# A change to a kernel

A Trainium2 kernel in Tile. Each change is traced through the code before it is run; then its result is given, and at the end why.

## The inputs

From the reference program:

~~~python
D_MODEL = 2048
BATCH = 1
SEQ = 256
DEPTH = 2
CHUNK = 64
Q_BLOCK = 128
N_MIXERS = 2
N_ATTN_LAYERS = (DEPTH + 1) // 2
N_GDN_LAYERS = DEPTH // 2
RMS_EPS = 1e-6
DIFF_HEADS = D_MODEL // 256
DIFF_HEAD_DIM = 128
DIFF_QK_DIM = 2 * DIFF_HEADS * DIFF_HEAD_DIM
DIFF_V_DIM = DIFF_HEADS * 2 * DIFF_HEAD_DIM
LAMBDA_STD = 0.1
GDN_HEAD_DIM = 128
GDN_QK_HEADS = D_MODEL // 128
GDN_V_HEADS = 2 * GDN_QK_HEADS
GDN_REPEAT = GDN_V_HEADS // GDN_QK_HEADS
GDN_KEY_DIM = GDN_QK_HEADS * GDN_HEAD_DIM
GDN_VALUE_DIM = GDN_V_HEADS * GDN_HEAD_DIM
GDN_CONV = 4
GDN_IN_DIM = 2 * GDN_KEY_DIM + 2 * GDN_VALUE_DIM + 2 * GDN_V_HEADS
D_FF = ((8 * D_MODEL // 3 + 127) // 128) * 128
FFN_CONV = 3
kernel_name = 'hybrid_diffattn_gdn_convffn'
_drawn_inputs = setup_inputs
def setup_inputs(seed: int = 0) -> dict:
    key = jax.random.key(seed)
    ks = jax.random.split(key, 24)
    f32 = jnp.float32
    def nrm(k, shape, scale):
        return jax.random.normal(k, shape, dtype=f32) * scale
    def gain(k, shape):
        return 1.0 + 0.02 * jax.random.normal(k, shape, dtype=f32)
    na, nb = N_ATTN_LAYERS, N_GDN_LAYERS
    dt = jnp.exp(jax.random.uniform(ks[16], (nb, GDN_V_HEADS), dtype=f32,
                                    minval=math.log(0.001), maxval=math.log(0.1)))
    return {
        'x': nrm(ks[0], (BATCH, SEQ, D_MODEL), 1.0),
        'mixer_norm': gain(ks[1], (DEPTH, D_MODEL)),
        'ffn_norm': gain(ks[2], (DEPTH, D_MODEL)),
        'diff_w_qkv': nrm(ks[3], (na, D_MODEL, 2 * DIFF_QK_DIM + DIFF_V_DIM), D_MODEL ** -0.5),
        'diff_q_norm': gain(ks[4], (na, DIFF_HEAD_DIM)),
        'diff_k_norm': gain(ks[5], (na, DIFF_HEAD_DIM)),
        'diff_lambda_q1': nrm(ks[6], (na, DIFF_HEAD_DIM), LAMBDA_STD),
        'diff_lambda_k1': nrm(ks[7], (na, DIFF_HEAD_DIM), LAMBDA_STD),
        'diff_lambda_q2': nrm(ks[8], (na, DIFF_HEAD_DIM), LAMBDA_STD),
        'diff_lambda_k2': nrm(ks[9], (na, DIFF_HEAD_DIM), LAMBDA_STD),
        'diff_subln': gain(ks[10], (na, 2 * DIFF_HEAD_DIM)),
        'diff_w_o': nrm(ks[11], (na, DIFF_V_DIM, D_MODEL), DIFF_V_DIM ** -0.5),
        'gdn_w_in': nrm(ks[12], (nb, D_MODEL, GDN_IN_DIM), D_MODEL ** -0.5),
        'gdn_conv_w': nrm(ks[13], (nb, GDN_CONV, 2 * GDN_KEY_DIM + GDN_VALUE_DIM), GDN_CONV ** -0.5),
        'gdn_A_log': jnp.log(jax.random.uniform(ks[14], (nb, GDN_V_HEADS), dtype=f32, minval=1.0, maxval=16.0)),
        'gdn_dt_bias': dt + jnp.log(-jnp.expm1(-dt)),
        'gdn_norm': gain(ks[15], (nb, GDN_HEAD_DIM)),
        'gdn_w_out': nrm(ks[17], (nb, GDN_VALUE_DIM, D_MODEL), GDN_VALUE_DIM ** -0.5),
        'ffn_w_up': nrm(ks[18], (DEPTH, D_MODEL, 2 * D_FF), D_MODEL ** -0.5),
        'ffn_conv_w': nrm(ks[19], (DEPTH, FFN_CONV, 2 * D_FF), FFN_CONV ** -0.5),
        'ffn_conv_b': nrm(ks[20], (DEPTH, 2 * D_FF), 0.02),
        'ffn_w_down': nrm(ks[21], (DEPTH, D_FF, D_MODEL), D_FF ** -0.5),
    }
def setup_inputs(seed=0):
    import zlib
    import numpy as np
    out = dict(_drawn_inputs(seed))
    spreads = {}
    factors = {'ffn_norm': 3.095,
     'diff_q_norm': 3.875,
     'diff_k_norm': 3.379,
     'diff_subln': 3.268,
     'gdn_norm': 6.932,
     'ffn_conv_b': 3.174}
    for name, (base, spread) in spreads.items():
        noise = np.random.default_rng([zlib.crc32(name.encode()), seed]).standard_normal(out[name].shape)
        drawn = base * np.exp(spread * noise) if base else spread * noise
        out[name] = __import__('jax').numpy.asarray(drawn.astype(out[name].dtype))
    for name, factor in factors.items():
        out[name] = (out[name] * factor).astype(out[name].dtype)
    return out
~~~

## The kernel

This version passes the check below. Parts that the changes do not touch are left out, as marked.

~~~python
import math
from collections import deque
from contextlib import ExitStack
import concourse.bass as bass
import concourse.tile as tile
from concourse import mybir
F32 = mybir.dt.float32
F32R = mybir.dt.float32r
AF = mybir.ActivationFunctionType
ALU = mybir.AluOpType
AX = mybir.AxisListType
PSUM = bass.MemoryType.PSUM
DATA = mybir.DependencyInfo(mybir.DependencyClass.Sync, mybir.DependencyReason.DATA)
P = 128
T = 256
D = 2048
KD = D // P
EPS = 1e-6
CK = 4
WARM = 18
LNEXP = "natural_log_exp_and_others"
class Trunk:
    def __init__(self, ctx, tc):
        self.tc, self.nc = tc, tc.nc
        nc = self.nc
        self.bg = deque()
        self.cp = ctx.enter_context(tc.tile_pool(name="cp", bufs=1))
        self.wp = ctx.enter_context(tc.tile_pool(name="wp", bufs=2))
        self.sp = ctx.enter_context(tc.tile_pool(name="sp", bufs=2))
        self.dps = ctx.enter_context(tc.tile_pool(name="dps", bufs=2, space=PSUM))
        self.dr = ctx.enter_context(tc.tile_pool(name="dr", bufs=1, space=bass.MemoryType.DRAM))
        self.mps = ctx.enter_context(tc.tile_pool(name="mps", bufs=4, space=PSUM))
        self.ones = self.cp.tile([P, P], F32, tag="ones", name="ones")
        nc.vector.memset(self.ones, 1.0)
        self.eps = self.cp.tile([P, 1], F32, tag="eps", name="eps")
        nc.vector.memset(self.eps, EPS)
        self.x = self.cp.tile([P, KD, T], F32, tag="x", name="x")
        self.hs = self.cp.tile([P, KD * 2 * T], F32R, tag="h", name="h")
        self.h = self.rows(self.hs, KD)
        self.onesr = self.cp.tile([P, P], F32R, tag="onesr", name="onesr")
        nc.vector.tensor_copy(self.onesr, self.ones)
        self.squares = []
        self.ss = None
        self.stat = False
        nc.scalar.preload_act_table_set(LNEXP)
    def rows(self, t, n):
        return [t[:, k * 2 * T:(k + 1) * 2 * T].rearrange("p (i t) -> p i t", i=2) for k in range(n)]
    def mp(self):
        return self.mps.tile([P, 512], F32, tag="mp", name="mp")
    def spawn(self, gen):
        self.bg.append(gen)
    def tick(self):
        for g in list(self.bg):
            if next(g, self) is self:
                self.bg.remove(g)
    def weights(self, ap):
        nc = self.nc
        nk, n = ap.shape[1:]
        def tile_(tag, dt, bufs):
            t = self.wp.tile([P, CK * T], dt, tag=tag, name=tag, bufs=bufs)
            return t[:, :nk * n].rearrange("p (k n) -> p k n", n=n)
        raw, hi, lo = tile_("raw", F32, 4), tile_("whi", F32R, 4), tile_("wlo", F32R, 4)
        self.loaded = nc.sync.dma_start(raw, ap)
        self.cast = nc.scalar.copy(hi, raw)
        nc.vector.tensor_tensor(lo, raw, hi.bitcast(F32), ALU.subtract)
        return hi, lo
    def chunks(self, kt, ck, first=0):
        c = [(k, min(ck, kt - k)) for k in range(0, kt, ck)]
        return [(0, first), (first, c[0][1] - first)] + c[1:] if first else c
    def banks(self):
        return self.dps.tile([P, 2, 2 * T], F32, tag="ps", name="ps")
    def dense(self, w, kt, acts, tiles=2, lead=0, wide=True):
        nc = self.nc
        ps = self.banks()
        n = 2 * T if wide else T
        for k0, nk in self.chunks(kt, CK, lead):
            hi, lo = self.weights(w[:, k0:k0 + nk, :])
            steps = [(k, c) for k in range(nk) for c in range(tiles)]
            if k0 + nk == kt:
                steps = [(k, c) for c in range(tiles) for k in range(nk)]
            for k, c in steps:
                a = acts(k0 + k)
                first, last = k0 + k == 0, k0 + k == kt - 1
                s = slice(c * P, (c + 1) * P)
                nc.tensor.matmul(ps[:, c, :n], hi[:, k, s], self.turns(a[:, :n // T, :]), start=first, stop=False)
                nc.tensor.matmul(ps[:, c, :T], lo[:, k, s], self.turns(a[:, :1, :]), start=False, stop=last and wide)
                if not wide:
                    nc.tensor.matmul(ps[:, c, :T], hi[:, k, s], self.turns(a[:, 1:, :]), start=False, stop=last)
            self.tick()
        return ps
    def turns(self, a):
        return a.rearrange("p i (q j) -> p i j q", q=2)
    def halves(self, ps):
        return [ps[:, :, i * T:(i + 1) * T].rearrange("p c (j q) -> p c q j", q=2) for i in range(2)]
    def merge(self, ps, u, pool=None, scaled=True):
        nc = self.nc
        n = u.shape[1]
        main, small = self.halves(ps[:, :n])
        v = "p c (q j) -> p c q j"
        if pool is None:
            r = self.rstd.rearrange("p (q j) -> p q j", q=2).unsqueeze(1).to_broadcast([P, n, 2, P])
            nc.vector.tensor_tensor(u.rearrange(v, q=2), main, r, ALU.mult)
            return
        t = pool.tile([P, 2, T], F32, tag="mt", name="mt", bufs=2)[:, :n]
# ... lines 105 to 108 left out
    def scale(self, u):
        self.nc.vector.tensor_tensor(u, u, self.rstd.unsqueeze(1).to_broadcast([P, u.shape[1], T]), ALU.mult)
    def dense_tok(self, w, kt, acts):
        nc = self.nc
        ps = self.banks()
        for k0, nk in self.chunks(kt, CK // 2):
            hi, lo = self.weights(w[:, k0:k0 + nk, :])
            for k in range(nk):
                a = acts(k0 + k)
                first, last = k0 + k == 0, k0 + k == kt - 1
                for c in range(2):
                    ah, al = (a[:, i, c * P:(c + 1) * P] for i in range(2))
                    wh, wl = self.turns(hi[:, k:k + 1, :]), self.turns(lo[:, k:k + 1, :])
                    nc.tensor.matmul(ps[:, c, :], ah, wh, start=first, stop=False)
                    nc.tensor.matmul(ps[:, c, :], ah, wl, start=False, stop=False)
                    nc.tensor.matmul(ps[:, c, :], al, wh, start=False, stop=last)
            self.tick()
        return ps
    def h_acts(self, k):
        return self.h[k]
    def norm_tile(self, k, gcol):
        nc = self.nc
        xt = self.x[:, k, :]
        hi, lo = self.h[k][:, 0, :], self.h[k][:, 1, :]
        nc.scalar.mul(hi, xt, gcol)
        nc.vector.scalar_tensor_tensor(lo, xt, gcol, hi.bitcast(F32), ALU.mult, ALU.subtract)
        self.squares.append(k)
    def add_squares(self):
        nc = self.nc
        for k in self.squares:
            if self.ss is None:
                self.ss = self.sp.tile([P, T], F32, tag="ss", name="ss", bufs=1)
                nc.scalar.square(self.ss, self.x[:, k, :])
                continue
            sq = self.sp.tile([P, T], F32, tag="sq", name="sq", bufs=2)
            nc.scalar.square(sq, self.x[:, k, :])
            nc.vector.tensor_tensor(self.ss, self.ss, sq, ALU.add)
        self.squares = []
    def first_squares(self, pool):
        nc = self.nc
        s2 = pool.tile([P, 2, T], F32, tag="s2", name="s2")
        for k in range(0, KD, 2):
            q2 = s2 if k == 0 else pool.tile([P, 2, T], F32, tag="sq", name="q2", bufs=2)
# ... lines 152 to 157 left out
        self.ss = self.sp.tile([P, T], F32, tag="ss", name="ss", bufs=1)
        nc.vector.tensor_tensor(self.ss, s2[:, 0, :], s2[:, 1, :], ALU.add)
        self.squares = []
    def norm_stat(self, wait=1, pool=None):
        nc = self.nc
        r = self.sp.tile([P, T + 2], F32, tag="rstd", name="rstd", bufs=1)
        self.rstd, self.rstdc = r[:, :T], r[:, T:]
        for _ in range(wait):
            yield
        if pool is not None:
            yield from self.first_squares(pool)
        self.add_squares()
        yield
        self.add_squares()
        ss, self.ss = self.ss, None
        ps = self.mp()
        nc.tensor.matmul(ps[:, :T], self.ones, ss, start=True, stop=True)
        for c in range(2):
            last = nc.tensor.matmul(
                ps[:, T + c:T + c + 1], ss[:, c * P:(c + 1) * P], self.ones[:, :1], start=True, stop=True)
        m = self.sp.tile([P, T + 2], F32, tag="sq", name="ms", bufs=2)
        nc.vector.tensor_scalar(m, ps[:, :T + 2], 1.0 / D, EPS, ALU.mult, ALU.add)
        with self.lnexp(last):
            self.root = nc.scalar.activation(r, m, AF.Ln)
            nc.scalar.activation(r, r, AF.Exp, scale=-0.5)
        nc.vector.tensor_tensor(m, m, r, ALU.mult)
        nc.vector.tensor_tensor(m, m, r, ALU.mult)
        nc.vector.tensor_scalar(m, m, -0.5, 1.5, ALU.mult, ALU.add)
        nc.vector.tensor_tensor(r, r, m, ALU.mult)
        self.stat = True
    def lnexp(self, inst):
        p = self.nc.scalar.preload_act_table_set(LNEXP)
        self.tc.add_manual_dep(p.ins, inst.ins.name, DATA)
        return self.tc.issue_after(p.ins)
    def conv(self, out, u, taps, bias):
        nc = self.nc
        n = len(taps)
        if bias is None:
            nc.scalar.mul(out, u, taps[n - 1])
        else:
            nc.scalar.activation(out, u, AF.Identity, bias=bias, scale=taps[n - 1])
        for j in range(1, n):
            nc.vector.scalar_tensor_tensor(
                out[:, j:], u[:, :T - j], taps[n - 1 - j], out[:, j:], ALU.mult, ALU.add)
    def rsqrt(self, out, ps, n):
        nc = self.nc
        nc.scalar.activation(out, ps, AF.Ln, bias=self.eps, scale=1.0 / n)
        nc.scalar.activation(out, out, AF.Exp, scale=-0.5)
    def split(self, out, a):
        self.nc.scalar.copy(out[:, 0], a)
        self.nc.vector.tensor_tensor(out[:, 1], a, out[:, 0].bitcast(F32), ALU.subtract)
    def total(self, out, parts):
        n = len(parts)
        for i, p in enumerate(parts):
            for j in range(2):
                last = self.nc.tensor.matmul(out, self.onesr, self.pairs(p[:, j]), start=i + j == 0, stop=i + j == n)
        return last
    def pairs(self, a):
        return a.rearrange("p c t -> p t c") if len(a.shape) == 3 else a.rearrange("p (c t) -> p t c", c=2)
    def apart(self, ps):
        return ps.rearrange("p (t c) -> p c t", c=2)
    def add_x(self, k, n, ps, wide=True):
        x = self.x[:, k:k + n, :].rearrange("p c (q j) -> p c q j", q=2)
        for part in self.halves(ps)[:1 + wide]:
            self.nc.vector.tensor_tensor(x, part, x, ALU.add)
    def add_out(self, blk, ps, done, wide=True):
        self.add_x(2 * blk, 2, ps, wide)
        if done:
            for c in range(2):
                done(2 * blk + c)
            self.add_squares()
    def project(self, w, kt, acts, done, final=False):
        n = KD // 2
        for b in range(n):
            ps = self.dense(w[b], kt, acts)
            if b < n - final:
                self.add_out(b, ps, done)
                continue
            for c in range(2):
                k = 2 * b + c
                self.add_x(k, 1, ps[:, c:c + 1])
                done(k)
    def ffn(self, w_up, w_down, nj, cols_ap, done, final=False):
        nc = self.nc
        self.spawn(self.norm_stat())
        with self.tc.tile_pool(name="fp", bufs=1) as fp:
            cols = fp.tile([P, 8 * nj + 64], F32, tag="fcols", name="fcols")[:, :8 * nj]
            cols = cols.rearrange("p (t h j) -> p t h j", t=4, h=2)
            nc.scalar.dma_start(cols, cols_ap)
            acts = []
            rows = self.rows(fp.tile([P, nj * 2 * T], F32R, tag="ac", name="ac"), nj)
            for j in range(nj):
                ps = self.dense(w_up[j], KD, self.h_acts)
                c = []
                u = fp.tile([P, 2, T], F32, tag="u", name="u", bufs=2)
                self.merge(ps, u, fp)
                for half in range(2):
                    o = fp.tile([P, T], F32, tag=f"cv{half}", name="cv", bufs=2)
                    c4 = [cols[:, t, half, j:j + 1] for t in range(4)]
                    self.conv(o, u[:, half, :], c4[:3], c4[3])
                    c.append(o)
                nc.scalar.activation(c[1], c[1], AF.Silu)
                a = c[0]
                nc.vector.tensor_tensor(a, c[0], c[1], ALU.mult)
                ac = rows[j]
                self.split(ac, a)
                acts.append(ac)
            self.project(w_down, nj, lambda k: acts[k], done, final)
    def attention(self, w_qk, w_v, w_o, nh, dist_ap, ident_ap, qg, kg, lvec, sub, start, done, lambda_init):
        nc, mp = self.nc, self.mp
        with self.tc.tile_pool(name="at", bufs=1) as at:
            self.spawn(self.norm_stat(4, at))
            qgs = at.tile([P, 1], F32, tag="qgs", name="qgs")
            subs = at.tile([P, 2], F32, tag="subs", name="subs")
            lp = at.tile([P, 2], F32, tag="lp", name="lp")
            nlam = at.tile([P, 1], F32, tag="nlam", name="nlam")
            dist = at.tile([P, 384], F32, tag="dist", name="dist")
            ident = at.tile([P, P], F32, tag="ident", name="ident")
            rng = [slice(0, P), slice(P, 384)]
            def prepare():
                for _ in range(5):
                    yield
                with self.tc.issue_after(self.loaded.ins):
                    nc.sync.dma_start(dist, dist_ap)
                    nc.sync.dma_start(ident, ident_ap)
                nc.vector.tensor_scalar(qgs, qg, P ** -0.5, None, ALU.mult)
                nc.vector.tensor_scalar(subs, sub, 1.0 - lambda_init, None, ALU.mult)
                for i in range(2):
                    nc.vector.tensor_tensor(
                        lp[:, i:i + 1], lvec[:, 2 * i:2 * i + 1], lvec[:, 2 * i + 1:2 * i + 2], ALU.mult)
                yield
                pl = mp()
                nc.tensor.matmul(pl[:, :2], self.ones, lp, start=True, stop=True)
                nc.scalar.activation(lp, pl[:, :2], AF.Exp)
                nc.vector.tensor_scalar(nlam, lp[:, 1:2], lp[:, 0:1], -lambda_init, ALU.subtract, ALU.add)
            self.spawn(prepare())
            def squares(r):
                sq = at.tile([P, 2, T], F32, tag="sq", name="sq", bufs=2)
                nc.scalar.square(sq, r)
                sp = at.tile([P, 2, 2, T], F32R, tag="sqp", name="sqp", bufs=3)
                self.split(sp, sq)
                return sp
            def normed(ps, gain):
                r = at.tile([P, 2, T], F32, tag="qkr", name="qkr", bufs=3)
                self.merge(ps, r, at, False)
                qn = at.tile([P, 2, T], F32, tag="qkn", name="qkn", bufs=4)
                def finish():
                    self.scale(r)
                    return squares(r)
                sq = finish() if self.stat else None
                def go(sq):
                    while not self.stat:
                        yield
                    sq = sq or finish()
                    yield
                    pn = mp()
                    self.total(pn, [sq])
                    ri = at.tile([P, 2, T], F32, tag="ri", name="ri", bufs=2)
                    self.rsqrt(ri, self.apart(pn), P)
                    nc.vector.scalar_tensor_tensor(qn, r, gain, ri, ALU.mult, ALU.mult)
                return qn, go(sq)
            def weigh(h, qn, kn, go, aT):
                yield from go
                yield
                slope = 2.0 ** (-8.0 * (h + 1) / nh)
                l = at.tile([P, 2, 2], F32, tag="l", name="l", bufs=2)
                pr = []
                for s in range(2):
                    sc = mp()
                    nc.tensor.matmul(sc[:, rng[0]], qn[:, s, :P], kn[:, s, :P], start=True, stop=True)
                    nc.tensor.matmul(sc[:, rng[1]], qn[:, s, P:], kn[:, s, :], start=True, stop=True)
                    t = at.tile([P, 384], F32, tag="sc", name="sc", bufs=4)
                    nc.vector.scalar_tensor_tensor(t, dist, -slope, sc[:, :384], ALU.mult, ALU.add)
                    nm = at.tile([P, 2], F32, tag="nm", name="nm", bufs=4)
                    for c in range(2):
                        nc.vector.tensor_reduce(nm[:, c:c + 1], t[:, rng[c]], AX.X, ALU.max, negate=True)
                        nc.scalar.activation(t[:, rng[c]], t[:, rng[c]], AF.Exp, bias=nm[:, c:c + 1],
                                             accum_out=l[:, s, c:c + 1])
                    pr.append(t)
                nc.vector.reciprocal(l, l)
                nc.vector.tensor_scalar(l[:, 1, :], l[:, 1, :], nlam, None, ALU.mult)
                for c in range(2):
                    a, b = pr[0][:, rng[c]], pr[1][:, rng[c]]
                    nc.vector.tensor_scalar(a, a, l[:, 0, c:c + 1], None, ALU.mult)
                    nc.vector.scalar_tensor_tensor(a, b, l[:, 1, c:c + 1], a, ALU.mult, ALU.add)
                yield
                yield
                pt = mp()
                for i in range(3):
                    nc.tensor.transpose(pt[:, i * P:(i + 1) * P], pr[0][:, i * P:(i + 1) * P], ident)
                nc.vector.tensor_copy(aT, pt[:, :384])
            outs = []
            def values(h, v, aT):
                yield
                po = mp()
                for e in range(2):
                    o = po[:, e * T:(e + 1) * T]
                    es = slice(e * P, (e + 1) * P)
                    nc.tensor.matmul(o, v[:, 0, es], aT[:, :T], start=True, stop=False)
                    nc.tensor.matmul(o[:, P:], v[:, 1, es], aT[:, T:], start=False, stop=True)
                sq = squares(po.rearrange("p (e t) -> p e t", e=2))
                yield
                pn = mp()
                self.total(pn[:, :T], [sq[:, :, e, :] for e in range(2)])
                ri = at.tile([P, 2, T], F32, tag="ri", name="ori", bufs=2)
                self.rsqrt(ri[:, 0, :].rearrange("p (c t) -> p c t", c=2), self.apart(pn[:, :T]), 2 * P)
                for e in range(2):
                    on = at.tile([P, T], F32, tag="on", name="on", bufs=2)
                    nc.vector.scalar_tensor_tensor(
                        on, po[:, e * T:(e + 1) * T], subs[:, e:e + 1], ri[:, 0, :], ALU.mult, ALU.mult)
                    ac = at.tile([P, 2, T], F32R, tag=f"ac{h}_{e}", name="ac")
                    self.split(ac, on)
                    outs.append(ac)
            aTs = []
            for h in range(nh):
                acts, lead = (self.h_acts, 0) if h else (start, 1)
                qn, go = normed(self.dense(w_qk[h], KD, acts, lead=lead), qgs)
                self.spawn(go)
                kn, go = normed(self.dense(w_qk[nh + h], KD, self.h_acts), kg)
                aT = at.tile([P, 384], F32, tag=f"aT{h}", name="aT")
                self.spawn(weigh(h, qn, kn, go, aT))
                aTs.append(aT)
            for h in range(0, nh, 2):
                pv = self.dense_tok(w_v[h // 2], KD, self.h_acts)
                v = at.tile([P, 2, 2 * T], F32, tag="v", name="v", bufs=2)
                for c in range(2):
                    nc.scalar.mul(v[:, c, :], pv[:, c, :], self.rstdc[:, c:c + 1])
                for i in range(2):
                    self.spawn(values(h + i, v[:, :, i * T:(i + 1) * T], aTs[h + i]))
            self.project(w_o, 2 * nh, lambda k: self.await_(outs, k), done)
    def await_(self, items, k):
        while len(items) <= k:
            self.tick()
        return items[k]
    def gdn(self, w_gate, w_in, w_z, w_out, nb, hb, gate_ap, const_ap, conv_col, ng, done):
        nc, tc, mp = self.nc, self.tc, self.mp
        nq = nb * hb
        nv = 2 * nq
        gh = min(2, hb)
        gv = 2 * gh
        with tc.tile_pool(name="gd", bufs=1) as gd:
            self.spawn(self.norm_stat())
            con = gd.tile([P, T], F32, tag="con", name="con")
            nc.sync.dma_start(con, const_ap[:, :T])
            ident, mask = con[:, :P], con[:, P:]
            early = gd.tile([P, 2 * T], F32, tag="qs", name="early", bufs=2)
            nc.sync.dma_start(early[:, :P], const_ap[:, T:])
            gp = gd.tile([P, 2, nv], F32, tag="gp", name="gp")
            nc.sync.dma_start(gp, gate_ap)
            TTs, Tas = [], []
            for i in range(2):
                TTs.append(gd.tile([P, 2 * gv, P], F32, tag=f"TT{i}", name="TT"))
                Tas.append(gd.tile([P, 2 * gv, 64], F32, tag=f"Ta{i}", name="Ta"))
                nc.gpsimd.memset(TTs[i], 0.0)
                nc.gpsimd.memset(Tas[i][:64], 0.0)
            quad = [slice(32 * s, 32 * s + 32) for s in range(4)]
            flat = "p i c -> p (i c)"
            gates = {}
            def lin(ps):
                u = gd.tile([P, 2, T], F32, tag="u", name="u", bufs=1)
                self.merge(ps, u)
                return u
            def convs(u, tiles):
                c = gd.tile([P, 2, T], F32, tag="cv", name="cv", bufs=4)
                for i in range(2):
                    self.conv(c[:, i, :], u[:, i, :], [conv_col(t, tiles[i]) for t in range(4)], None)
                nc.scalar.activation(c, c, AF.Silu)
                return c
            def keys(hq, c, cc, b0, res):
                sq = gd.tile([P, 2, T], F32, tag="qs", name="qs", bufs=2)
                nc.scalar.square(sq, c)
                sp = gd.tile([P, 2, 2, T], F32R, tag="qp", name="qp", bufs=1)
                self.split(sp, sq)
                def fetch():
                    d = gd.tile([P, 2, 384], F32, tag="lt", name="lt", bufs=hb)
                    nc.sync.dma_start(d, gates["rows"][2 * hq:2 * hq + 2, :].unsqueeze(0).to_broadcast([P, 2, 384]))
                    return d
                d = fetch() if "rows" in gates else None
                yield
                yield
                while "rows" not in gates:
                    yield
                if d is None:
                    d = fetch()
                    yield
                    yield
                gc = gates["col"]
                dv = d[:, :, :T].rearrange("p v (t c) -> p v t c", t=2)
                m4 = mask.unsqueeze(1).unsqueeze(1).to_broadcast([P, 2, 2, P])
# ... lines 447 to 458 left out
                for r in (k, q):
                    p = mp()
                    nc.tensor.matmul(p[:, :P], k[:, P:], r[:, P:], start=True, stop=True)
                    nc.tensor.matmul(p[:, P:384], k[:, :P], r, start=True, stop=True)
                    prods.append(p)
                lt = d
                qkt = gd.tile([P, 2, 384], F32, tag="qkt", name="qkt", bufs=hb)
# ... lines 466 to 476 left out
            def invert(cc, lqs, inv):
                while len(lqs) < 2 * hb:
                    yield
                x = gd.tile([P, 32, 32], F32, tag="s4", name="X", bufs=3)
                nc.vector.transpose(x.rearrange(flat), cc.rearrange(flat))
                t = gd.tile([P, 32, 32], F32, tag="s4", name="Ti", bufs=3)
                nc.vector.tensor_scalar(t, x, -1.0, None, ALU.mult)
                nc.vector.memset(t.rearrange(flat)[:, ::33], 1.0)
                for j in range(1, 31):
                    m = 31 - j
                    tmp = gd.tile([P, T], F32, tag="tmp", name="tmp", bufs=1)
# ... lines 488 to 494 left out
                ttc = gd.tile([P, 32, 32], F32, tag="s4", name="ttc", bufs=3)
                nc.vector.transpose(ttc.rearrange("p m i -> p i m"), t)
                tcc = gd.tile([P, 32, 32], F32, tag="s4", name="tcc", bufs=3)
                nc.vector.transpose(tcc.rearrange("p m c -> p c m"), t.rearrange("p i c -> p c i"))
                inv += [ttc, tcc]
            def levels(TT, Ta, lts, ttc, tcc, m0):
# ... lines 501 to 503 left out
                def small(n):
                    return mp()[:, :nm * n].rearrange("p (m c) -> p m c", m=nm)
# ... lines 506 to 514 left out
                pc = gd.tile([P, 2 * gv, 32], F32, tag="pc", name="pc", bufs=2)
# ... lines 516 to 538 left out
            def to_tokens(c, vt, g, ready):
                yield
                yield
                p = mp()
                for t in range(2):
                    for i in range(2):
                        nc.tensor.transpose(p[:, (2 * t + i) * P:(2 * t + i + 1) * P], c[:, i, t * P:(t + 1) * P], ident)
                nc.scalar.copy(vt[:, :, g:g + 2, :], p.rearrange("p (t v c) -> p t v c", t=2, v=2))
                ready.append(g)
            def group(gi, gr, lqs, inv, vt, ready, zts, acts):
# ... lines 549 to 558 left out
                yield
                def prod(terms):
                    p = mp().rearrange("p (v c) -> p v c", c=P)
                    for v in range(n):
                        for i, (l, r) in enumerate(terms):
                            nc.tensor.matmul(p[:, v, :], l(v), r[:, v, :], start=i == 0, stop=i == len(terms) - 1)
                    return p[:, :n, :]
                w0 = gd.tile([P, gv, P], F32, tag="w0", name="w0", bufs=1)
# ... lines 567 to 575 left out
                s = gd.tile([P, 2, gv], F32, tag="os", name="os", bufs=2)
                os = []
                for t in range(2):
# ... lines 579 to 584 left out
                    sq = gd.tile([P, gv, P], F32, tag="qs", name="osq", bufs=2)
# ... lines 586 to 602 left out
                for v0 in range(0, n, 2):
# ... lines 604 to 608 left out
                    oc = gd.tile([P, 2, 2, T], F32R, tag="oc", name="oc", bufs=hb)
# ... lines 610 to 613 left out
                    acts += [oc[:, i] for i in range(2)]
            def out(b, acts):
                for blk in range(KD // 2):
                    ps = self.dense(w_out[b * (KD // 2) + blk], 2 * hb, lambda k: self.await_(acts, k), wide=False)
                    self.add_out(blk, ps, done if b == nb - 1 else None, False)
            pg = self.dense(w_gate, KD, self.h_acts, tiles=1, wide=False)
            self.spawn(self.gates(gd, pg, nv, gp, ident, early, gates))
            pend = None
            for b in range(nb):
                heads = range(b * hb, (b + 1) * hb)
                cc = gd.tile([P, 32, 32], F32, tag="s4", name="Cc", bufs=3)
# ... lines 625 to 628 left out
                for op, i in plan + [("v", i) for i in range(1, hb)]:
# ... lines 630 to 635 left out
                    elif op == "z":
                        gr = groups[i]
                        zt = zts[i] = gd.tile([P, 2, gv, P], F32, tag="vz", name="zt", bufs=4)
# ... lines 639 to 642 left out
                    else:
                        gi = i // gh
                        gr = groups[gi]
                        if i == gr[0]:
                            vt = gd.tile([P, 2, gv, P], F32, tag="vz", name="vt", bufs=4)
# ... lines 648 to 650 left out
                        c = convs(lin(self.dense(w_in[hq * 2 + 1], KD, self.h_acts, wide=False)),
                                  (2 * nq + 2 * hq, 2 * nq + 2 * hq + 1))
                        self.spawn(to_tokens(c, vt, 2 * (i - gr[0]), ready))
                if pend:
                    out(*pend)
                pend = (b, acts)
            out(*pend)
    def gates(self, gd, pg, nv, gp, ident, early, res):
        nc, mp = self.nc, self.mp
        triu, rows = early[:, :P], early[:nv, P:]
        t0 = gd.tile([P, 4, 2, 64], F32, tag="vz", name="gt0", bufs=4)
        t1 = gd.tile([P, 4, 2, 64], F32, tag="vz", name="gt1", bufs=4)
        y, e, s, r, q = [t[:, :, :2 * nv] for t in (t0[:, 0], t0[:, 1], t0[:, 2], t0[:, 3], t1[:, 0])]
        w = t1[:, 1:3].rearrange("p a t c -> p a (t c)")
        lin = gd.tile([P, T], F32, tag="tmp", name="glin", bufs=1)
# ... lines 666 to 670 left out
        for t in range(2):
            nc.vector.tensor_scalar(y[:, t, :nv], pt[:, t, :nv], -1.0, None, ALU.mult)
            nc.vector.tensor_tensor(y[:, t, nv:], pt[:, t, nv:], gp[:, 1, :], ALU.add)
        nc.vector.scalar_tensor_tensor(e, y, -1.0, y, ALU.mult, ALU.min)
        nc.scalar.activation(e, e, AF.Exp)
        nc.vector.tensor_scalar(r, e, 2.0, None, ALU.add)
        nc.vector.reciprocal(r, r)
        nc.vector.tensor_tensor(s, e, r, ALU.mult)
        nc.vector.tensor_tensor(r, s, s, ALU.mult)
        nc.vector.tensor_scalar(q, r, 1.0 / 15, None, ALU.mult)
        for k in range(13, 1, -2):
            nc.vector.scalar_tensor_tensor(q, q, 1.0 / k, r, ALU.add, ALU.mult)
        nc.vector.scalar_tensor_tensor(q, q, 1.0, s, ALU.add, ALU.mult)
        nc.vector.tensor_scalar(y, y, 0.0, None, ALU.max)
        nc.vector.scalar_tensor_tensor(q, q, 2.0, y, ALU.mult, ALU.add)
        a = gd.tile([P, nv], F32, tag="ga", name="ga")
# ... lines 687 to 694 left out
        pc = mp()[:, :2 * nv].rearrange("p (t h) -> p t h", t=2)
        nc.tensor.matmul(pc[:, 0, :], triu, w[:, 0, :nv], start=True, stop=True)
        nc.tensor.matmul(pc[:, 1, :], triu, w[:, 1, :nv], start=True, stop=False)
        nc.tensor.matmul(pc[:, 1, :], self.ones, w[:, 0, :nv], start=False, stop=True)
        col = gd.tile([P, 2, nv], F32, tag="gc", name="gc")
        nc.vector.scalar_tensor_tensor(col, pc, -1.0, q[:, :, :nv], ALU.mult, ALU.subtract)
        pr = mp()[:, :T]
        nc.tensor.matmul(pr[:, :P], w[:, 0, :], triu, start=True, stop=True)
        nc.tensor.matmul(pr[:, P:], w[:, 0, :], self.ones, start=True, stop=False)
        nc.tensor.matmul(pr[:, P:], w[:, 1, :], triu, start=False, stop=True)
        nc.scalar.copy(rows[:, P:], pr[:nv])
        nc.scalar.copy(rows[:, :P], pr[:nv, P:])
        res["rows"] = self.dr.tile([nv, 384], F32, tag="grow", name="grow")
        nc.sync.dma_start(res["rows"], rows)
        res["col"] = col
NH = 8
NJ = 43
NQ = 16
NB, HB = 4, 4
NV = 2 * NQ
def _tiles(a):
    return a.reshape(-1, P).T
def _layout(inputs):
    import numpy as np
    f = np.float32
    x = {k: np.asarray(v) for k, v in inputs.items()}
    col = [
        _tiles(x["mixer_norm"].reshape(-1)), _tiles(x["ffn_norm"].reshape(-1)),
        _tiles(x["diff_q_norm"][0]), _tiles(x["diff_k_norm"][0]),
        _tiles(x["diff_lambda_q1"][0]), _tiles(x["diff_lambda_k1"][0]),
        _tiles(x["diff_lambda_q2"][0]), _tiles(x["diff_lambda_k2"][0]),
        _tiles(x["diff_subln"][0]), _tiles(x["gdn_norm"][0]),
        _tiles(x["gdn_conv_w"].reshape(-1)),
    ]
    def blocks(w, kt, starts):
        w = w.reshape(kt, P, -1)
        return np.stack([np.concatenate([w[:, :, a:a + n] for a, n in s], 2) for s in starts]).transpose(0, 2, 1, 3)
    def pairs(n):
        return [[(T * i, T)] for i in range(n)]
    kd, vd, ff = NQ * P, NV * P, NJ * P
# ... lines 735 to 738 left out
    gz = [[(2 * kd + vd + h * T, 2 * T)] for h in range(0, NQ, 2)]
    go = x["gdn_w_out"][0].reshape(NB, 2 * HB, P, D // T, T).transpose(0, 3, 2, 1, 4)
    up = [[(j * P, P), (ff + j * P, P)] for j in range(NJ)]
    q, k = np.arange(P)[:, None], np.arange(T)[None]
    dist = []
    for t, n in ((0, P), (1, T)):
        d = np.abs(q + t * P - k[:, :n]).astype(f)
        d[k[:, :n] // 64 > (q + t * P) // 64] = 1e30
        dist.append(d)
    i = np.arange(P)
    later = i[None] >= i[:, None]
    m = np.where(later, f(0), f(-1e30))
    const = [np.eye(P), m, later]
    fcols = [
        np.concatenate([_tiles(x["ffn_conv_w"][i].reshape(-1)), _tiles(x["ffn_conv_b"][i])], 1).reshape(P, 4, 2, NJ)
        for i in range(2)]
    def turned(w):
        return w.reshape(*w.shape[:-1], T, 2).swapaxes(-1, -2).reshape(w.shape)
    out = {
        "x": x["x"][0].T.reshape(KD, P, T).transpose(1, 0, 2),
        "cols": np.concatenate(col, 1),
        "w_qk": blocks(x["diff_w_qkv"][0], KD, pairs(2 * NH)),
        "w_v": turned(blocks(x["diff_w_qkv"][0], KD, [[(2 * NH * T + T * h, 2 * T)] for h in range(0, NH, 2)])),
        "w_o": blocks(x["diff_w_o"][0], 2 * NH, pairs(D // T)),
        "dist": np.concatenate(dist, 1),
        "fcols0": fcols[0],
        "fcols1": fcols[1],
        "w_up0": blocks(x["ffn_w_up"][0], KD, up),
        "w_down0": blocks(x["ffn_w_down"][0], NJ, pairs(D // T)),
        "w_gate": np.pad(wi[:, 2 * kd + 2 * vd:], ((0, 0), (0, P - 2 * NV))).reshape(KD, P, P).transpose(1, 0, 2),
        "w_in": blocks(wi, KD, gin),
        "w_z": turned(blocks(wi, KD, gz)),
        "w_out": go.reshape(NB * (D // T), P, 2 * HB, T),
        "gate": np.broadcast_to(np.stack([x["gdn_A_log"][0], x["gdn_dt_bias"][0]]), (P, 2, NV)),
        "const": np.concatenate(const, 1).astype(f),
        "w_up1": blocks(x["ffn_w_up"][1], KD, up),
        "w_down1": blocks(x["ffn_w_down"][1], NJ, pairs(D // T)),
    }
    return {k: np.ascontiguousarray(v) for k, v in out.items()}
def trunk_kernel(tc, a, out):
    nc = tc.nc
    with ExitStack() as ctx:
        t = Trunk(ctx, tc)
        n = a["cols"].shape[1]
        cols = t.cp.tile([P, n], F32, tag="cols", name="cols")
        nc.sync.dma_start(cols[:, :KD], a["cols"][:, :KD])
        parts = t.chunks(KD, CK, 1)
        def load():
            if parts:
                k, n = parts.pop(0)
                nc.sync.dma_start(t.x[:, k:k + n, :], a["x"][:, k:k + n, :])
        load()
        pos = [0]
        warm = t.mp()
        for _ in range(WARM):
            nc.tensor.matmul(warm[:, :P], t.onesr, t.onesr, start=True, stop=True)
        def take(n):
            pos[0] += n
            return cols[:, pos[0] - n:pos[0]]
        def one(c, i):
            return c[:, i:i + 1]
        mixer, ffn = take(2 * KD), take(2 * KD)
        qg, kg, lvec, sub, ng = take(1), take(1), take(4), take(2), take(1)
        gconv = take(4 * 4 * NQ)
        def then(gain, layer):
            return lambda k: t.norm_tile(k, one(gain, layer * KD + k))
        starts = [k for k, _ in parts]
        begun = []
        def start(k):
            if len(begun) <= k:
                if k == 0 or k in starts:
                    load()
                if k == KD - 1:
                    with tc.issue_after(t.loaded.ins):
                        nc.sync.dma_start(cols[:, KD:], a["cols"][:, KD:])
                then(mixer, 0)(k)
                begun.append(k)
            return t.h[k]
        t.attention(a["w_qk"], a["w_v"], a["w_o"], NH, a["dist"], a["const"][:, :P], qg, kg, lvec, sub, start, then(ffn, 0),
                    0.8 - 0.6 * math.exp(-0.3 * 0))
        t.ffn(a["w_up0"], a["w_down0"], NJ, a["fcols0"], then(mixer, 1))
        t.gdn(a["w_gate"], a["w_in"], a["w_z"], a["w_out"], NB, HB, a["gate"], a["const"],
              lambda tap, tile_: one(gconv, tap * 4 * NQ + tile_), ng, then(ffn, 1))
        t.ffn(a["w_up1"], a["w_down1"], NJ, a["fcols1"],
              lambda k: nc.sync.dma_start(out[:, k, :], t.x[:, k, :]), final=True)
def kernel(**inputs):
    import concourse.bacc as bacc
    from concourse.bass_utils import run_bass_kernel_spmd
    arrays = _layout(inputs)
    nc = bacc.Bacc("TRN2", target_bir_lowering=False, num_devices=1)
    aps = {k: nc.dram_tensor(k, v.shape, mybir.dt.from_np(v.dtype), kind="ExternalInput").ap()
           for k, v in arrays.items()}
    out = nc.dram_tensor("out", (P, KD, T), F32, kind="ExternalOutput").ap()
    with tile.TileContext(nc, schedule_with_timeline_sim=True) as tc:
        trunk_kernel(tc, aps, out)
    r = run_bass_kernel_spmd(nc, [arrays], core_ids=[0]).results[0]["out"]
    return r.transpose(1, 0, 2).reshape(1, D, T).transpose(0, 2, 1)
~~~

## The check

Each version is built for the chip and then run in the instruction-level simulator with its race detector on. The run must end, and the outputs must be finite and agree with the reference within bounds. A version can fail by a data race, a semaphore race, a deadlock, NaN or inf, wrong values, a read of memory that it has not written, or a refusal by the build. The simulator fills memory that was never written with NaN and refuses most reads of bytes that still belong to an earlier tile. Tile gives a tile its slot at its first write; tiles of one tag take their slots in the order in which the code first writes them, while other ready work may be reordered; a deadlock over slots is found when the kernel is built. The race detector takes semaphore waits and drains, with what follows from them, as order. Queue order serves between TensorE's matmuls and transposes, except in the row-tile case below; on another engine it does not order a compute instruction's write after an earlier compute instruction's read, whatever the distance. It also counts as data races, when nothing orders them, two engines on one PSUM bank and 32-partition quadrant, reads included; two matmuls from different row tiles of one tiling mode into one bank and quadrant; and two Pool instructions in which different Q7 cores both read or both write the same 16 partitions, the cores being counted from each operand's start partition. A wait on an engine's compute instruction covers its earlier compute instructions. Most reads of SBUF or PSUM bytes last written under another tensor's name are refused, padding included.

## Change 1, to the kernel above

~~~diff
--- before.py
+++ after.py
@@ -17,7 +17,7 @@
 KD = D // P
 EPS = 1e-6
 CK = 4
-WARM = 18
+WARM = 13
 LNEXP = "natural_log_exp_and_others"
 class Trunk:
     def __init__(self, ctx, tc):
@@ -34,7 +34,8 @@
         nc.vector.memset(self.ones, 1.0)
         self.eps = self.cp.tile([P, 1], F32, tag="eps", name="eps")
         nc.vector.memset(self.eps, EPS)
-        self.x = self.cp.tile([P, KD, T], F32, tag="x", name="x")
+        self.gx = self.cp.tile([P, KD + KD * T], F32, tag="x", name="x")
+        self.x = self.gx[:, KD:].rearrange("p (k t) -> p k t", t=T)
         self.hs = self.cp.tile([P, KD * 2 * T], F32R, tag="h", name="h")
         self.h = self.rows(self.hs, KD)
         self.onesr = self.cp.tile([P, P], F32R, tag="onesr", name="onesr")
@@ -55,25 +56,47 @@
                 self.bg.remove(g)
     def weights(self, ap):
         nc = self.nc
-        nk, n = ap.shape[1:]
+        n = ap.shape[-1]
+        m = math.prod(ap.shape[1:])
         def tile_(tag, dt, bufs):
-            t = self.wp.tile([P, CK * T], dt, tag=tag, name=tag, bufs=bufs)
-            return t[:, :nk * n].rearrange("p (k n) -> p k n", n=n)
+            t = self.wp.tile([P, CK * T], dt, tag=tag, name=tag, bufs=bufs)[:, :m]
+            if len(ap.shape) == 4:
+                return t.rearrange("p (b k n) -> p b k n", n=n, b=ap.shape[1])
+            return t.rearrange("p (k n) -> p k n", n=n)
         raw, hi, lo = tile_("raw", F32, 4), tile_("whi", F32R, 4), tile_("wlo", F32R, 4)
         self.loaded = nc.sync.dma_start(raw, ap)
         self.cast = nc.scalar.copy(hi, raw)
         nc.vector.tensor_tensor(lo, raw, hi.bitcast(F32), ALU.subtract)
         return hi, lo
-    def chunks(self, kt, ck, first=0):
-        c = [(k, min(ck, kt - k)) for k in range(0, kt, ck)]
-        return [(0, first), (first, c[0][1] - first)] + c[1:] if first else c
+    def chunks(self, kt, ck):
+        return [(k, min(ck, kt - k)) for k in range(0, kt, ck)]
+    def firsts(self):
+        return [(0, 1), (1, 1)] + self.chunks(KD, 2)[1:]
+    def dense_two(self, w, acts):
+        nc = self.nc
+        ps = [self.banks(), self.banks()]
+        w = w.rearrange("b p k n -> p b k n")
+        for k0, nk in self.firsts():
+            for k in range(nk):
+                acts(k0 + k)
+            hi, lo = self.weights(w[:, :, k0:k0 + nk, :])
+            for b in range(2):
+                for c in range(2):
+                    s = slice(c * P, (c + 1) * P)
+                    for k in range(nk):
+                        a = acts(k0 + k)
+                        first, last = k0 + k == 0, k0 + k == KD - 1
+                        nc.tensor.matmul(ps[b][:, c, :], hi[:, b, k, s], self.turns(a), start=first, stop=False)
+                        nc.tensor.matmul(ps[b][:, c, :T], lo[:, b, k, s], self.turns(a[:, :1, :]), start=False, stop=last)
+            self.tick()
+        return ps
     def banks(self):
         return self.dps.tile([P, 2, 2 * T], F32, tag="ps", name="ps")
-    def dense(self, w, kt, acts, tiles=2, lead=0, wide=True):
+    def dense(self, w, kt, acts, tiles=2, wide=True):
         nc = self.nc
         ps = self.banks()
         n = 2 * T if wide else T
-        for k0, nk in self.chunks(kt, CK, lead):
+        for k0, nk in self.chunks(kt, CK):
             hi, lo = self.weights(w[:, k0:k0 + nk, :])
             steps = [(k, c) for k in range(nk) for c in range(tiles)]
             if k0 + nk == kt:
@@ -370,10 +393,10 @@
                     outs.append(ac)
             aTs = []
             for h in range(nh):
-                acts, lead = (self.h_acts, 0) if h else (start, 1)
-                qn, go = normed(self.dense(w_qk[h], KD, acts, lead=lead), qgs)
+                pq, pk = (None, None) if h else self.dense_two(w_qk[:2], start)
+                qn, go = normed(pq or self.dense(w_qk[2 * h], KD, self.h_acts), qgs)
                 self.spawn(go)
-                kn, go = normed(self.dense(w_qk[nh + h], KD, self.h_acts), kg)
+                kn, go = normed(pk or self.dense(w_qk[2 * h + 1], KD, self.h_acts), kg)
                 aT = at.tile([P, 384], F32, tag=f"aT{h}", name="aT")
                 self.spawn(weigh(h, qn, kn, go, aT))
                 aTs.append(aT)
@@ -755,9 +778,9 @@
     def turned(w):
         return w.reshape(*w.shape[:-1], T, 2).swapaxes(-1, -2).reshape(w.shape)
     out = {
-        "x": x["x"][0].T.reshape(KD, P, T).transpose(1, 0, 2),
+        "x": np.concatenate([col[0][:, :KD], x["x"][0].T.reshape(KD, P, T).transpose(1, 0, 2).reshape(P, KD * T)], 1),
         "cols": np.concatenate(col, 1),
-        "w_qk": blocks(x["diff_w_qkv"][0], KD, pairs(2 * NH)),
+        "w_qk": blocks(x["diff_w_qkv"][0], KD, [[(T * (h + i), T)] for h in range(NH) for i in (0, NH)]),
         "w_v": turned(blocks(x["diff_w_qkv"][0], KD, [[(2 * NH * T + T * h, 2 * T)] for h in range(0, NH, 2)])),
         "w_o": blocks(x["diff_w_o"][0], 2 * NH, pairs(D // T)),
         "dist": np.concatenate(dist, 1),
@@ -781,12 +804,12 @@
         t = Trunk(ctx, tc)
         n = a["cols"].shape[1]
         cols = t.cp.tile([P, n], F32, tag="cols", name="cols")
-        nc.sync.dma_start(cols[:, :KD], a["cols"][:, :KD])
-        parts = t.chunks(KD, CK, 1)
+        parts = t.firsts()
         def load():
             if parts:
                 k, n = parts.pop(0)
-                nc.sync.dma_start(t.x[:, k:k + n, :], a["x"][:, k:k + n, :])
+                s = slice(KD + k * T if k else 0, KD + (k + n) * T)
+                nc.sync.dma_start(t.gx[:, s], a["x"][:, s])
         load()
         pos = [0]
         warm = t.mp()
@@ -810,8 +833,8 @@
                     load()
                 if k == KD - 1:
                     with tc.issue_after(t.loaded.ins):
-                        nc.sync.dma_start(cols[:, KD:], a["cols"][:, KD:])
-                then(mixer, 0)(k)
+                        nc.sync.dma_start(cols, a["cols"])
+                then(t.gx[:, :KD], 0)(k)
                 begun.append(k)
             return t.h[k]
         t.attention(a["w_qk"], a["w_v"], a["w_o"], NH, a["dist"], a["const"][:, :P], qg, kg, lvec, sub, start, then(ffn, 0),
~~~

### Trace

1. Hunks in order.
 - `WARM` goes from 18 to 13: fewer warm matmuls into one `mp` tile.
 - `self.x` becomes a view of `self.gx`, `[P, KD + KD*T]`, tag `x`: 16 more F32 per partition (64 bytes).
 - `weights` accepts 4-D access patterns. Tags `raw`, `whi`, `wlo` are unchanged.
 - `chunks` loses `first`; `firsts` and `dense_two` are added; `dense` loses `lead`.
 - Attention: head 0 takes q and k from `dense_two(w_qk[:2], start)`; other heads index `w_qk[2*h]` and `w_qk[2*h+1]`.
 - `_layout`: `x` gains 16 gain columns in front; `w_qk` is interleaved q,k.
 - `trunk_kernel`: the early `cols[:, :KD]` load is gone, `load` fills `gx`, and all of `cols` is loaded at `k == KD - 1`. `norm_tile` takes its gain from `t.gx[:, :KD]`.

2. Warm matmuls. `t.onesr` is written by `tensor_copy` in `__init__`, and each matmul has start and stop. Thirteen in place of eighteen changes no data. Closed.

3. The chunk list. `chunks(16, 2)` is (0,2),(2,2)...(14,2), eight entries. `firsts()` is (0,1),(1,1),(2,2),(4,2),(6,2),(8,2),(10,2),(12,2),(14,2): nine entries covering 0..15 once.

4. The x loads. The first `load()` pops (0,1): `s = slice(0, 16 + 256)`, which holds the gains and row 0. `starts` is then [1,2,4,6,8,10,12,14]. `start(0)` loads (1,1) into 272:528, `start(1)` loads (2,2) into 528:1040, `start(2)` loads (4,2), and `start(12)` loads (14,2) into 3600:4112, the end of the tile. Each row is loaded before its own `norm_tile`. The gain `one(gx[:, :KD], k)` lies in columns 0..15, written by the first DMA. The host side puts `col[0][:, :KD]`, the layer 0 mixer gains, in those columns. Closed.

5. Weights in 4-D. `w_qk[:2]` rearranged is (128, 2, 16, 256); a slice with nk = 2 gives m = 2*2*256 = 1024 = `CK * T`, and nk = 1 gives 512. The view "p (b k n)" has b = 2, matching the source order. The copy and the subtract use equal shapes. Does the index match? Block 0 starts at `T*(0+0)` (q of head 0), block 1 at `T*(0+8)` (k of head 0). For head h, `2*h` is q and `2*h+1` is k. Closed.

6. PSUM. `ps` is [P, 2, 512] F32, two banks; `dps` has bufs 2, so the two `banks()` tiles use four banks and `mps` uses four: eight. Does interleaving of groups lose sums? Each (b, c) pair has its own bank. The Trainium skill's PSUM page says the clear by a first matmul covers one 2 KiB bank on the written quadrants. Start is set only at k = 0 on the wide matmul, and the `lo` matmul adds on columns already set. The last is k = 15 with stop. Every group's first matmul covers all 512 columns. Closed.

7. Background generators. `dense_two` has `self.tick()` in the body of its `k0` loop, so nine ticks run for head 0, with nk rows begun before each. Formerly the first `dense` had five chunks (1,3,4,4,4) and so five ticks.

8. The moved `cols` load. Who writes `cols` before its first read? The only write left is `nc.sync.dma_start(cols, a["cols"])`, traced when `k == KD - 1`. `start(15)` is called in the ninth chunk (14,2), before tick 9. Readers are `qg`, `kg`, `lvec`, `sub`, `ng`, `gconv`, `mixer` and `ffn`, all slices of `cols` by `take`.

9. `prepare` is unchanged and reads them after five yields. It is spawned before any dense call. `next` takes it to a yield at each tick: tick 1 reaches the first yield, tick 5 the fifth, and tick 6 runs `tensor_scalar(qgs, qg, P ** -0.5, ...)`, then `tensor_scalar(subs, sub, ...)` and the `lvec` products.
 - Before the change, tick 5 came after the last chunk of the first dense, in which `start(15)` had issued `cols[:, KD:]`. Tick 6 then fell in the second dense, after that write in the trace.
 - After the change, tick 6 follows the sixth chunk (8,2). Only rows 0..9 have been begun. `start(15)` comes three chunks later.
 So the read of `qg` = `cols[:, 64:65]` is traced with no writer of `cols` in front of it at all.

10. Can something still order the later DMA ahead of the read? Tile derives dependencies from the access history in traced order, so the DMA at chunk 9 is a write after that read and has to follow it, not precede it. The read at tick 6 therefore has no producer. Could another tick shift the count the other way? Ticks before chunk 6 come only from `dense_two`; `await_` is used later. Could `issue_after(self.loaded.ins)` help? It wraps only the `dist` and `ident` DMAs, and `self.loaded` is then the weight DMA of chunk 6. Nothing delays `prepare`. The removed `cols[:, :KD]` load had also given `cols` its first write and slot at the start; now the tile has no slot at that point.

11. Is there a second place like this? `norm_stat(4, at)` enters `first_squares` at tick 5, when x rows 0..9 have been loaded (`start(6)` issued (8,2)). It reads pairs of x up to row 15. Its lines 152 to 157 are left out, and they may hold yields, so this is not decided.

12. Remaining readers. `kg` is read in `go` after `self.stat` is set, and `normed` itself runs only after `dense_two` returns, so it follows the DMA. `then(ffn, 0)` and `gconv` come much later. `norm_tile` in chunk 1 reads only `gx`. `pq or self.dense(...)` needs the PSUM tile to be truthy; no printed line shows otherwise. The final output reads `t.x`, a view of `gx`, which is consistent.

13. Weighing. The finding of steps 8 to 10 holds on every schedule: `qg`, `sub` and `lvec` are read from `cols` before anything wrote it. Memory never written is refused or holds NaN, and the read itself comes before any NaN could reach an output. The `first_squares` place is only possible. The forecast is a read of never-written memory, first met at the `qgs` scaling in `prepare`; the chief alternative is that the build stops on a tile with no slot.

Verdict before the run: it reads memory that it has not written, or goes out of bounds (chance of passing: 4 in 100).

### Result

The version read memory that it had not written, or went out of bounds.

~~~text
RuntimeError: Attempt to read data for sbuf tensor cols_81 (id: 11) accessed memory that's uninitialized
~~~

## Trying a fix

Steps 8 to 10 found it: `cols_81` is `cols`, read by `prepare` at tick 6 before chunk 9 loads it. Nine yields move that read to tick 10. Step 11's `first_squares` likely shares the slip; seven waits enter it at tick 8, with every x load traced.

~~~diff
--- before.py
+++ after.py
@@ -290,5 +290,5 @@
         nc, mp = self.nc, self.mp
         with self.tc.tile_pool(name="at", bufs=1) as at:
-            self.spawn(self.norm_stat(4, at))
+            self.spawn(self.norm_stat(7, at))
             qgs = at.tile([P, 1], F32, tag="qgs", name="qgs")
             subs = at.tile([P, 2], F32, tag="subs", name="subs")
@@ -299,5 +299,5 @@
             rng = [slice(0, P), slice(P, 384)]
             def prepare():
-                for _ in range(5):
+                for _ in range(9):
                     yield
                 with self.tc.issue_after(self.loaded.ins):
~~~

`qgs`, `subs` and `lp` then follow `start(15)` in the trace. `first_squares` yields at least once, so `squares` is cleared at tick 9 or later, with all sixteen rows in it. The risk is the later statistic: were there eight yields, it comes at tick 17, with three `qkr` tiles and three `sqp` tiles pending, just the slots of each. The left-out yields and a further hidden fault keep some doubt. Chance of passing: 84 in 100.

The patched version passed the check.

The pass confirms that the two counts together close the fault; neither was run alone, so `norm_stat(7, at)` is not proven necessary. The patched version was not run on a chip. The patch cures the `cols` read and gives up the earlier trace places of `prepare` and the statistic. That `first_squares` shares the slip, and when it clears `squares`, rests on left-out lines, as do the try's words on its yields.

## Why change 1 failed

The deciding rule is the check's: most reads of memory that was never written are refused, and this read of `cols` was one of them. Tile takes dependencies in traced order, so a load traced after the read is held behind it. Before the change, the five chunks of the first `dense` put `start(15)` ahead of tick 6, so the same five yields sufficed. A chip would be harmed: it would compute `qgs`, `subs` and `nlam` from leftover SBUF bytes (not run).

The trace in hindsight. The forecast was right. Step 9 decided it by counting five yields against nine chunks, and the result bears it out.

The result also settles step 13's alternative of a build stop over a missing slot: the program was built, and the simulator refused the read.

Step 11's doubt rests on left-out lines of `first_squares` and stays open. The step looked at loads alone. `first_squares` also ends with `self.squares = []`, so an end before `start(15)` would leave later rows in the list, to be added to the sum again. In the patched version it is entered at tick 8, after `start(12)` has issued (14,2). No run shows whether the old count of 4 would have failed by itself.

To carry over. When a change re-chunks a loop that ticks background generators, or moves a load to a later trip, recount each generator's yields against the trip where its operands are first written, because Tile orders by the traced sequence.
